# A change to a kernel

A Trainium2 kernel in Tile for eight cores. Each change is traced through the code before it is run; then its result is given, and at the end why.

## The inputs

From the reference program:

~~~python
D_MODEL = 1024
BATCH = 1
SEQ = 512
DEPTH = 1
CHUNK = 64
EPS = 1e-6
A_HEADS = 8
A_KV_HEADS = 2
A_HEAD_DIM = 64
A_GROUP = A_HEADS // A_KV_HEADS
A_WINDOW = 128
A_WINDOW_CHUNKS = A_WINDOW // CHUNK
REL_BUCKETS = 32
REL_MAX_DIST = 128
B_HEADS = 4
B_KEY_DIM = 128
B_VAL_DIM = 128
B_CONV = 4
B_CONV_CH = 2 * B_HEADS * B_KEY_DIM + B_HEADS * B_VAL_DIM
MEM_LEN = 256
X_HEADS = 4
X_HEAD_DIM = 128
N_GROUPS = 4
EXPERTS_PER_GROUP = 8
N_EXPERTS = N_GROUPS * EXPERTS_PER_GROUP
TOP_K_IN_GROUP = 2
D_EXPERT = 256
IN_SIZES = (A_HEADS * A_HEAD_DIM, A_KV_HEADS * A_HEAD_DIM, A_KV_HEADS * A_HEAD_DIM,
            B_HEADS * B_KEY_DIM, B_HEADS * B_KEY_DIM, B_HEADS * B_VAL_DIM, B_HEADS * B_VAL_DIM,
            B_HEADS, B_HEADS, D_MODEL, D_MODEL)
IN_COLS = sum(IN_SIZES)
kernel_name = "hybrid_swa_gdn_hmoe_block"
~~~

The reference program's inputs, by name, type and shape, before any split over the cores:

~~~text
x: bfloat16 [1, 512, 1024]
mem: bfloat16 [1, 256, 1024]
rel_bias_table: bfloat16 [32, 8]
norm_mix_g: bfloat16 [1, 1024]
w_in: bfloat16 [1, 1024, 4872]
a_sink: bfloat16 [1, 8]
b_conv_w: bfloat16 [1, 4, 1536]
b_A_log: bfloat16 [1, 4]
b_dt_bias: bfloat16 [1, 4]
b_norm_g: bfloat16 [1, 128]
w_up_a: bfloat16 [1, 512, 1024]
w_up_b: bfloat16 [1, 512, 1024]
w_out: bfloat16 [1, 1024, 1024]
norm_x_g: bfloat16 [1, 1024]
norm_mem_g: bfloat16 [1, 1024]
w_cq: bfloat16 [1, 1024, 512]
w_ck: bfloat16 [1, 1024, 512]
w_cv: bfloat16 [1, 1024, 512]
w_co: bfloat16 [1, 512, 1024]
norm_ffn_g: bfloat16 [1, 1024]
w_group_router: bfloat16 [1, 1024, 4]
b_group_router: bfloat16 [1, 4]
w_expert_router: bfloat16 [1, 1024, 32]
b_expert_router: bfloat16 [1, 32]
w_exp_gate: bfloat16 [1, 32, 1024, 256]
w_exp_up: bfloat16 [1, 32, 1024, 256]
w_exp_down: bfloat16 [1, 32, 256, 1024]
norm_final_g: bfloat16 [1024]
~~~

## The kernel

This version passes the check below. Parts that the changes do not touch are left out, as marked.

~~~python
import numpy as np
import ml_dtypes
import concourse.bass as bass
from concourse import mybir
BF = mybir.dt.bfloat16
F32 = mybir.dt.float32
AF = mybir.ActivationFunctionType
ALU = mybir.AluOpType
AX = mybir.AxisListType
ALLC = ("core_a", "core_b", "hbm")
GROUPS = [list(range(8))]
NEG = -30000.0
def input_shard_spec():
    return {
        "rel_bias_table": (None, ALLC),
        "a_sink": (None, ALLC),
        "b_A_log": (None, ("core_a", "core_b")),
        "b_dt_bias": (None, ("core_a", "core_b")),
        "w_ck": (None, None, ALLC),
        "w_cv": (None, None, ALLC),
        "w_exp_gate": (None, ALLC, None, None),
        "w_exp_up": (None, ALLC, None, None),
        "w_exp_down": (None, ALLC, None, None),
    }
_THR = [1, 2, 3, 4, 5, 6, 7, 8, 12, 16, 23, 32, 46, 64, 91]
def _bucket(rel):
    n = abs(rel)
    return (16 if rel > 0 else 0) + sum(n >= t for t in _THR)
def _consts():
    i = np.arange(128)
    r, c = i[:, None], i[None, :]
    same = (r // 64) == (c // 64)
    mats = {}
    mats["ident"] = np.eye(128)
    mats["ones"] = np.ones((128, 128))
    mats["U1"] = same & (r <= c)
    mats["SEL"] = same & (r > c)
    ch = np.zeros((128, 2))
    ch[:64, 0] = 1
    ch[64:, 1] = 1
    mats["CH"] = ch
    mats["MS"] = np.where(same & (r > c), 0.0, NEG)
    mats["MIT"] = np.where(same & (r <= c), 0.0, NEG)
    mats["D16"] = (r // 16) == (c // 16)
    mats["B32T"] = ((r // 32) == (c // 32)) & (r // 16 % 2 == 0) & (c // 16 % 2 == 1)
    mats["B64T"] = same & (r // 32 % 2 == 0) & (c // 32 % 2 == 1)
    mats["J"] = np.eye(128)[::-1]
    q = 127 - r
    j = np.arange(256)[None, :]
    kc = (j - 128) // 64
    qc = q // 64
    valid = (kc == qc) | (kc == qc - 1)
    mats["MR"] = np.where(valid, 0.0, NEG)
    oh = np.zeros((128, 384))
    for t in range(383):
        oh[_bucket(t - 255), t] = 1.0
    mats["OH"] = oh
    mats["FOLD"] = (r % 64) == (c % 64)
    mats["TRI"] = (r % 64) < (c % 64)
    mats["IOTA"] = np.tile(np.arange(1, 65)[None, :], (128, 1))
    offs, cols, o = {}, [], 0
    for k, m in mats.items():
        m = np.asarray(m, dtype=np.float32)
        offs[k] = (o, m.shape[1])
        cols.append(m)
        o += m.shape[1]
    return np.concatenate(cols, axis=1).astype(ml_dtypes.bfloat16), offs
def kernel(tc, ins, outs):
    import contextlib
    nc = tc.nc
    V, S, T, P, Y = nc.vector, nc.scalar, nc.tensor, nc.gpsimd, nc.sync
    out = outs[0]
    cnp, coff = _consts()
    cdram = nc.inline_tensor(cnp, name="k_consts")
    pid = nc.sync.partition_id()
    ppid = nc.gpsimd.partition_id()
    ds = bass.ds
    with contextlib.ExitStack() as st:
        pool = st.enter_context(tc.sbuf_pool(name="main", bufs=1))
        work = st.enter_context(tc.sbuf_pool(name="work", bufs=2))
        psum = st.enter_context(tc.psum_pool(name="ps", bufs=4))
        dram = st.enter_context(tc.tile_pool(name="dr", bufs=1, space=bass.MemoryType.DRAM))
        mst = st.enter_context(contextlib.ExitStack())
        cur = [mst.enter_context(tc.sbuf_pool(name="mix", bufs=1))]
        lvp = mst.enter_context(tc.sbuf_pool(name="lvp", bufs=12))
        tmp = mst.enter_context(tc.sbuf_pool(name="tmp", bufs=3))
        SH = {"x0": "s0", "AT": "s0", "x1": "s1", "GLI": "s1", "x2t": "s2", "R": "s2", "x3t": "s3", "kdz": "s3"}
        def tl(shape, dt=BF, name=None):
            return cur[0].tile(shape, dt, name=name, **({"tag": SH[name]} if name in SH else {}))
        def pl(shape, dt=BF, name=None, tag=None):
            return pool.tile(shape, dt, name=name, **({"tag": tag} if tag else {}))
        cnt = [0]
        def ps(shape=(128, 512), dt=F32, tag="a"):
            cnt[0] += 1
            return psum.tile(list(shape), dt, name=f"ps{cnt[0]}", tag=tag, bufs={"a": 4, "b": 2, "c": 2}[tag])
        def bc(ap, shape):
            return ap.to_broadcast(shape)
        x = ins["x"][0]
        xt = [tl([128, 1024], name=n) for n in ("x0", "x1", "x2t", "x3t")]
        cst = pl([128, cnp.shape[1]], name="cst")
        n1 = coff["MS"][0]
        rows = pl([64, 128], name="rows")
        V.memset(rows[:], 0.0)
        Y.dma_start(out=xt[0][:], in_=x[0:128, :])
        S.dma_start(out=cst[:, 0:n1], in_=cdram[:, 0:n1])
        for t in range(1, 4):
            Y.dma_start(out=xt[t][:], in_=x[t * 128:(t + 1) * 128, :])
        P.dma_start(out=rows[0:8, :], in_=ins["norm_mix_g"][0, :].rearrange("(a b) -> a b", b=128))
        phb = ppid // 2
        cw_ = ins["b_conv_w"][0]
        for j in range(3):
            P.dma_start(out=rows[40 + 4 * j:44 + 4 * j, :], in_=cw_[:, ds(phb * 128 + 512 * j, 128)])
        scl = tl([128, 4], name="scl")
        P.dma_start(out=scl[:, 1:2], in_=ins["b_A_log"][0, :].partition_broadcast(128))
        P.dma_start(out=scl[:, 2:3], in_=ins["b_dt_bias"][0, :].partition_broadcast(128))
        S.dma_start(out=cst[:, n1:], in_=cdram[:, n1:])
        def C(n, lo=0, hi=None):
            o, w = coff[n]
            hi = w if hi is None else hi
            return cst[:, o + lo:o + hi]
        ident = C("ident")
        hb = pid // 2
        win = ins["w_in"][0].rearrange("(k p) n -> p k n", p=128)
        wtm = tl([128, 8, 66], name="wtm")
        wk = tl([128, 8, 128], name="wk")
        wq = tl([128, 8, 128], name="wq")
        wv = tl([128, 8, 128], name="wv")
        wz = tl([128, 8, 128], name="wz")
        wsq = tl([128, 8, 64], name="wsq")
        wsk = tl([128, 8, 64], name="wsk")
        wg = tl([128, 8, 2, 128], name="wg")
        Y.dma_start(out=wtm[:, :, 64:65], in_=win[:, :, ds(hb + 2816, 1)])
        Y.dma_start(out=wtm[:, :, 65:66], in_=win[:, :, ds(hb + 2820, 1)])
        Y.dma_start(out=wtm[:, :, 0:64], in_=win[:, :, ds((pid // 4) * 64 + 640, 64)])
        Y.dma_start(out=wk[:], in_=win[:, :, ds(hb * 128 + 1280, 128)])
        Y.dma_start(out=wq[:], in_=win[:, :, ds(hb * 128 + 768, 128)])
        Y.dma_start(out=wv[:], in_=win[:, :, ds(hb * 128 + 1792, 128)])
# ... lines 138 to 143 left out
        P.dma_start(out=tabl[:], in_=ins["rel_bias_table"][:, :])
        P.dma_start(out=scl[:, 0:1], in_=ins["a_sink"][0, :].partition_broadcast(128))
        for i, n in ((1, "norm_x_g"), (2, "norm_mem_g"), (3, "norm_ffn_g")):
            P.dma_start(out=rows[i * 8:(i + 1) * 8, :], in_=ins[n][0, :].rearrange("(a b) -> a b", b=128))
        P.dma_start(out=rows[32:40, :], in_=ins["norm_final_g"][:].rearrange("(a b) -> a b", b=128))
        P.dma_start(out=rows[52:53, :], in_=ins["b_norm_g"][:, :])
# ... lines 150 to 179 left out
        for e in range(4):
            Y.dma_start(out=weg[:, e], in_=ins["w_exp_gate"][0, e].rearrange("(k p) n -> p k n", p=128))
        def const(val, name, p=128):
            t_ = pl([p, 1], F32, name=name)
            V.memset(t_[:], val)
            return t_
# ... lines 186 to 192 left out
        for i in range(14):
            T.matmul(pw[:], wz0[:, 0:128], wz0[:], start=True, stop=True)
        def gains(lo, hi, name):
            pt = ps([128, 64], BF, tag="b")
            T.transpose(pt[:], rows[:], ident[0:64, 0:64])
            c_ = pl([128, 64], F32, name=name)
            V.tensor_copy(c_[:, lo:hi], pt[:, lo:hi])
            return c_
# ... lines 201 to 204 left out
        def newton_rsqrt(dst, xv, n, scale, add, nm):
            v = work.tile([128, 8], F32, name="nv" + nm, tag="nv")
            V.tensor_scalar(v[:, 0:n], xv, scale, add, ALU.mult, ALU.add)
            y = work.tile([128, 8], F32, name="ny" + nm, tag="ny")
            t_ = work.tile([128, 8], F32, name="nt" + nm, tag="nt")
# ... lines 210 to 212 left out
            for it in range(3):
                V.tensor_tensor(t_[:, 0:n], y[:, 0:n], y[:, 0:n], ALU.mult)
                V.scalar_tensor_tensor(t_[:, 0:n], t_[:, 0:n], -0.5, v[:, 0:n], ALU.mult, ALU.mult)
                V.scalar_tensor_tensor(y[:, 0:n] if it < 2 else dst, t_[:, 0:n], 1.5, y[:, 0:n], ALU.add, ALU.mult)
            return v
        cg = gains(0, 8, "cg")
        def hnorm(src, t, dst, rs, g, tag):
            h = work.tile([128, 1024], BF, name="h", tag="h")
            V.tensor_scalar(h[:], src[:], rs, None, ALU.mult)
            pp = ps([128, 8, 128], BF, tag=tag)
            for k in range(8):
                T.transpose(pp[:, k, :], h[:, k * 128:(k + 1) * 128], ident)
            V.tensor_tensor(dst, pp[:], bc(g.unsqueeze(2), [128, 8, 128]), ALU.mult)
        def ssq(src, col, eng):
            junk = work.tile([128, 1024], BF, name="junk", tag="junk")
            if eng == "S":
                S.activation(junk[:], src[:], AF.Square, accum_out=ssx[:, col:col + 1])
            else:
                V.tensor_tensor_reduce(junk[:], src[:], src[:], 1.0, 0.0, ALU.mult, ALU.add, ssx[:, col:col + 1])
        for t in range(4):
            ssq(xt[t], t, "S" if t != 1 else "V")
            lnv = work.tile([128, 1], F32, name="lnv")
            S.activation(lnv[:], ssx[:, t:t + 1], AF.Ln, bias=eps[:], scale=1.0 / 1024)
# ... lines 236 to 241 left out
        for j in (1, 0, 2):
            P.tensor_tensor(dcv[:, j], bc(ident.unsqueeze(1), [128, 4, 128]),
                            bc(cols[:, 40 + 4 * j:44 + 4 * j].unsqueeze(2), [128, 4, 128]), ALU.mult)
        eA = tl([128, 1], F32, name="eA")
        S.activation(eA[:], scf[:, 1:2], AF.Exp)
        neA = tl([128, 1], F32, name="neA")
        V.tensor_scalar(neA[:], eA[:], -1.0, None, ALU.mult)
        def proj(w, tag, m=128):
            p_ = ps([m, 512], tag=tag)
            for k in range(8):
                T.matmul(p_[:], w(k), hT[:, k, :], start=(k == 0), stop=(k == 7))
            return p_
# ... lines 254 to 259 left out
        mab = tl([128, 4], F32, name="mab")
        V.tensor_single_scalar(mab[:], xa[:], 0.0, ALU.max)
        nab = tl([128, 4], F32, name="nab")
        V.scalar_tensor_tensor(nab[:], mab[:], -2.0, xa[:], ALU.mult, ALU.add)
# ... lines 264 to 266 left out
        NS = mybir.DependencyInfo(mybir.DependencyClass.NoSync, mybir.DependencyReason.DATA)
        def after(i, j):
            tc.add_manual_dep(i.ins, j.ins.name, NS, reason="act table order")
            return i
# ... lines 271 to 280 left out
        for nm, w, ci in (("k", wk, 1), ("q", wq, 0), ("v", wv, 2)):
# ... lines 282 to 284 left out
            if nm == "q":
                V.tensor_copy(raw[:, 4:516], p_[:])
            else:
                S.copy(raw[:, 4:516], p_[:])
            pc = ps(tag="a")
            for i in range(4):
                T.matmul(pc[:], dcv[:, ci, i, :], raw[:, 1 + i:513 + i], start=(i == 0), stop=(i == 3))
            th = tmp.tile([128, 512], BF, name=f"th{nm}", tag="t")
# ... lines 293 to 297 left out
        GU = tl([128, 4, 128], name="GU")
        GS = tl([128, 4, 128], name="GS")
# ... lines 300 to 312 left out
        pD = ps([128, 4, 128], tag="c")
        T.matmul(pD[:], C("U1"), GS[:], start=True, stop=False)
        T.matmul(pD[:], ident, bc(C("MS").unsqueeze(1), [128, 4, 128]), start=False, stop=True)
        dec = tl([128, 4, 128], name="dec")
        after(S.activation(dec[:], pD[:], AF.Exp), tblA)
        pDT = ps([128, 4, 128], tag="c")
        T.matmul(pDT[:], C("SEL"), GU[:], start=True, stop=False)
        T.matmul(pDT[:], ident, bc(C("MIT").unsqueeze(1), [128, 4, 128]), start=False, stop=True)
        decT = tl([128, 4, 128], name="decT")
        after(S.activation(decT[:], pDT[:], AF.Exp), tblA)
# ... lines 323 to 326 left out
        sqk = tmp.tile([128, 512], BF, name="sqk", tag="t")
# ... lines 328 to 350 left out
        for t in range(4):
            T.transpose(pLT[:, t, :], Lf[:, t, :], ident)
        def bm(n):
            return bc(C(n).unsqueeze(1), [128, 4, 128])
        N1 = tl([128, 4, 128], name="N1")
        V.tensor_tensor(N1[:], Lf[:], bm("D16"), ALU.mult)
        N1T = tl([128, 4, 128], name="N1T")
        V.tensor_tensor(N1T[:], pLT[:], bm("D16"), ALU.mult)
        def mm4(l, r):
            p_ = ps([128, 4, 128])
            for t in range(4):
                T.matmul(p_[:, t, :], l[:, t, :], r[:, t, :], start=True, stop=True)
            return p_
        def lv(nm):
            return lvp.tile([128, 4, 128], BF, name=nm, tag="lv")
        def evac(p_, nm, eng):
            d = lv(nm)
            if eng == "S":
                S.copy(d[:], p_[:])
            else:
                V.tensor_copy(d[:], p_[:])
            return d
        def evadd(p_, a, nm):
            d = lv(nm)
            V.tensor_tensor(d[:], p_[:], a[:], ALU.add)
            return d
# ... lines 377 to 379 left out
        N2T = evac(mm4(N1, N1T), "N2T", "V")
        P.tensor_tensor(X1[:], N1[:], bm("ident"), ALU.add)
        P.tensor_tensor(Y1[:], N1T[:], bm("ident"), ALU.add)
        LTs = tl([128, 4, 128], name="LTs")
        S.copy(LTs[:], pLT[:])
        N4 = evac(mm4(N2T, N2), "N4", "S")
        N4T = evac(mm4(N2, N2T), "N4T", "S")
# ... lines 387 to 411 left out
        GLI = tl([128, 8, 128], name="GLI")
        P.tensor_tensor(GLI[:], bc(ident.unsqueeze(1), [128, 8, 128]), bc(gcols[:, 8:16].unsqueeze(2), [128, 8, 128]), ALU.mult)
        R = tl([128, 4, 256], name="R")
        kdz = tl([128, 4, 2, 128], name="kdz")
        pk = ps([128, 4, 128], BF, tag="c")
        for t in range(4):
            T.transpose(pk[:, t, :], kT[:, t * 128:(t + 1) * 128], ident)
        pv = ps([128, 4, 128], BF, tag="c")
        for t in range(4):
            T.transpose(pv[:, t, :], vT[:, t * 128:(t + 1) * 128], ident)
        ktm = tl([128, 4, 128], name="ktm")
        S.copy(ktm[:], pk[:])
        vtm = tl([128, 4, 128], name="vtm")
        S.copy(vtm[:], pv[:])
        P.tensor_tensor(R[:, :, 0:128], vtm[:], bc(crv[:].unsqueeze(2), [128, 4, 128]), ALU.mult)
        P.tensor_tensor(R[:, :, 128:256], ktm[:], bc(crk[:].unsqueeze(2), [128, 4, 128]), ALU.mult)
        for j in range(2):
            P.tensor_tensor(kdz[:, :, j, :], ktm[:], bc(kds[:, :, j:j + 1], [128, 4, 128]), ALU.mult)
        qg = tl([128, 512], name="qg")
        P.tensor_tensor(qg[:], qT[:], gamB[:], ALU.mult)
# ... lines 432 to 441 left out
        p_ = proj(lambda k: wsq[:, k, :], "b", 64)
        aq = tl([64, 512], name="aq")
        S.activation(aq[:], p_[:], AF.Copy, scale=0.125)
        p_ = proj(lambda k: wsk[:, k, :], "b", 64)
# ... lines 446 to 451 left out
        bdr = dram.tile([1, 384], BF, name="bdr")
# ... lines 453 to 457 left out
        p_ = proj(lambda k: wz[:, k, :], "b")
        thz = tmp.tile([128, 512], BF, name="thz", tag="t")
        after(S.activation(thz[:], p_[:], AF.Tanh, scale=0.5), tblA)
        zz = tmp.tile([128, 512], BF, name="zz", tag="t")
# ... lines 462 to 468 left out
        for g in range(2):
            p_ = proj(lambda k: wg[:, k, g, :], "b")
            tg = tmp.tile([128, 512], BF, name="tg", tag="t")
# ... lines 472 to 483 left out
        PT_ = tl([128, 4, 2, 128], name="PT_")
        pya = ps([64, 512], tag="b")
        pes = tl([128, 4, 256], name="pes")
        for hf in range(2):
            p_ = ps([128, 2, 256], tag="c")
            for i in range(2):
                t = 2 * hf + i
                lo = 128 if t == 0 else 0
                T.matmul(p_[:, i, lo:], C("J"), rev[:, lo:], start=True, stop=False)
                T.matmul(p_[:, i, lo:], aq[:, t * 128:(t + 1) * 128], ak[:, t * 128 - 128 + lo:(t + 1) * 128], start=False, stop=True)
                V.reduce_max(mx[:, t:t + 1], p_[:, i, lo:], axis=AX.X)
            hs = slice(2 * hf, 2 * hf + 2)
            V.tensor_scalar(nmx[:, hs], mx[:, hs], scf[:, 0:1], -1.0, ALU.max, ALU.mult)
            for i in range(2):
                t = 2 * hf + i
                lo = 128 if t == 0 else 0
                after(S.activation(pes[:, t, lo:], p_[:, i, lo:], AF.Exp, bias=nmx[:, t:t + 1], accum_out=sm[:, t:t + 1]), tblA)
        V.tensor_scalar(es[:], nmx[:], scf[:, 0:1], None, ALU.add)
# ... lines 502 to 504 left out
        for t in range(4):
            lo = 128 if t == 0 else 0
            V.tensor_scalar(pes[:, t, lo:], pes[:, t, lo:], sm[:, t:t + 1], None, ALU.mult)
            i0 = 1 if t == 0 else 0
            ptp = ps([128, 2, 128], BF, tag="c")
            for i in range(i0, 2):
                T.transpose(ptp[:, i, :], pes[:, t, i * 128:(i + 1) * 128], ident)
            S.copy(PT_[:, t, i0:, :], ptp[:, i0:, :])
            for i in range(i0, 2):
                T.matmul(pya[:, t * 128:(t + 1) * 128], av[:, t - 1 + i, :], PT_[:, t, i, :], start=(i == i0), stop=(i == 1))
        senda = tl([64, 512], name="senda")
        S.copy(senda[:], pya[:])
        recva = pl([64, 8, 64], name="recva")
        with tc.collective(replica_groups=GROUPS, shared_outs=[recva[:]], sems=1) as cc:
# ... lines 519 to 531 left out
        AT = tl([128, 8, 128], name="AT")
        for hf in range(2):
            p_ = ps([128, 2, 256])
            for i in range(2):
                t = hf * 2 + i
                T.matmul(p_[:, i, :], wn[:, t, :], kdz[:, t].rearrange("p a b -> p (a b)"), start=True, stop=False)
                T.matmul(p_[:, i, :], ident, GLI[:, 2 * t:2 * t + 2, :].rearrange("p a b -> p (a b)"), start=False, stop=True)
            (S.copy if hf == 0 else V.tensor_copy)(AT[:, hf * 4:hf * 4 + 4, :].rearrange("p a b -> p (a b)"),
                                                   p_[:].rearrange("p a b -> p (a b)"))
        CT = tl([128, 4, 128], name="CT")
        p_ = ps([128, 4, 128])
        for t in range(4):
            T.matmul(p_[:, t, :], wn[:, t, :], aqkT[:, t, :], start=True, stop=False)
            T.matmul(p_[:, t, :], ident, qg[:, t * 128:(t + 1) * 128], start=False, stop=True)
        S.copy(CT[:], p_[:])
        Sn = [None]
        for n in range(7):
            p_ = ps([128, 128], tag="a")
            t, j = n // 2, n % 2
            T.matmul(p_[:], kdz[:, t, j, :], u0[:, t, :], start=True, stop=(n == 0))
            if n > 0:
                T.matmul(p_[:], AT[:, n, :], Sn[n][:], start=False, stop=True)
            s_ = tl([128, 128], name=f"S{n + 1}")
            V.tensor_copy(s_[:], p_[:])
# ... lines 556 to 561 left out
        for hf in range(2):
            cs_ = slice(hf * 256, hf * 256 + 256)
            po = ps([128, 256], tag="c")
            for tt in range(2):
                t = hf * 2 + tt
                T.matmul(po[:, tt * 128:(tt + 1) * 128], u0[:, t, :], aqkT[:, t, :], start=True, stop=False, skip_group_check=True)
                for j in range(2):
                    n = 2 * t + j
                    if n > 0:
                        T.matmul(po[:, (2 * tt + j) * 64:(2 * tt + j + 1) * 64], Sn[n][:], CT[:, t, j * 64:(j + 1) * 64], start=False, stop=True, skip_group_check=True)
            osq = tmp.tile([128, 256], BF, name="osq", tag="t")
            S.activation(osq[:], po[:], AF.Square)
            pn = ps([128, 256], tag="b")
            T.matmul(pn[:], C("ones"), sqq[:, cs_], start=True, stop=False)
            T.matmul(pn[:], C("ones"), osq[:], start=False, stop=True)
            lno = tmp.tile([128, 256], F32, name="lno", tag="t4")
            after(S.activation(lno[:], pn[:], AF.Ln, bias=epso[:], scale=1.0 / 128), tblB)
            ro = tmp.tile([128, 256], BF, name="ro", tag="t")
            after(S.activation(ro[:], lno[:], AF.Exp, scale=-0.5), tblB)
            oz = tmp.tile([128, 256], BF, name="oz", tag="t")
            V.tensor_tensor(oz[:], po[:], zg[:, cs_], ALU.mult)
            V.tensor_tensor(sendb[:, cs_], oz[:], ro[:], ALU.mult)
        with tc.collective(replica_groups=GROUPS, shared_outs=[recvb[:]], sems=1) as cc:
            inc = cc.remote_dma_broadcast_einops(recvb[:], sendb[:], remote_sem=cc.sems[0], rearrange="R p (S t) -> S p R t")
            cc.wait_inc(cc.sems[0], inc, acquire=[recvb[:]])
        mT = tl([128, 8, 256], name="mT")
        for t in range(2):
            ssq(memt[t], 4 + t, "V")
        newton_rsqrt(rsx[:, 4:6], ssx[:, 4:6], 2, 1.0 / 1024, 1e-6, "m")
        for t in range(2):
            hnorm(memt[t], t, mT[:, :, t * 128:(t + 1) * 128], rsx[:, 4 + t:5 + t], cols[:, 16:24], "b")
        kvs = tl([64, 256], name="kvs")
        p_ = ps([64, 256], tag="b")
        for k in range(8):
            T.matmul(p_[:], wck[:, k, :], mT[:, k, :], start=(k == 0), stop=(k == 7))
        V.tensor_copy(kvs[:], p_[:])
        p_ = ps([128, 2, 64], tag="b")
        for t in range(2):
            for k in range(8):
                T.matmul(p_[:, t, :], mT[:, k, t * 128:(t + 1) * 128], wcv[:, k, :], start=(k == 0), stop=(k == 7))
        vvs = tl([128, 2, 64], name="vvs")
        V.tensor_copy(vvs[:], p_[:])
        kg = dram.tile([8, 64, 256], BF, name="kg")
        vrec = pl([128, 2, 8, 64], name="vrec")
        with tc.collective(replica_groups=GROUPS, shared_outs=[kg[:], vrec[:]], sems=2) as cc:
            i1 = cc.remote_dma_broadcast_einops(kg[:], kvs[:], remote_sem=cc.sems[0], repeat="R p f -> S R p f")
            i2 = cc.remote_dma_broadcast_einops(vrec[:], vvs[:], remote_sem=cc.sems[1], repeat="R p i f -> S p i R f")
            cc.wait_inc(cc.sems[0], i1, acquire=[kg[:]])
            cc.wait_inc(cc.sems[1], i2, acquire=[vrec[:]])
        KT = pl([128, 4, 256], name="KT")
        P.dma_start(out=KT[:], in_=kg[:].rearrange("(h r) p f -> (r p) h f", r=2))
        xTo = pl([128, 8, 64], name="xTo")
        p_ = ps([128, 4, 128], BF, tag="b")
        for i in range(4):
            T.transpose(p_[:, i, :], xo[:, i * 128:(i + 1) * 128], ident)
        V.tensor_copy(xTo[:].rearrange("p (h i) t -> p i h t", h=2), p_[:].rearrange("p i (h t) -> p i h t", h=2))
        wrf = pl([128, 8, 36], F32, name="wrf")
        V.tensor_tensor(wrf[:], wr[:], bc(cols[:, 24:32].unsqueeze(2), [128, 8, 36]), ALU.mult)
        pA = ps([128, 8, 64], tag="b")
        for m in range(8):
            for r in range(8):
                T.matmul(pA[:, m, :], wupa[:, r, m * 128:(m + 1) * 128], recva[:, r, :], start=(r == 0), stop=(r == 7))
        ma = pl([128, 8, 64], name="ma")
        V.tensor_tensor(ma[:], pA[:], recvG[:, 0], ALU.mult)
        xoP = pl([128, 512], name="xoP")
        P.tensor_copy(xoP[:], xo[:])
        mst.close()
        cur[0] = st.enter_context(tc.sbuf_pool(name="late", bufs=1, reuse_waits="tile"))
        weu = tl([128, 4, 8, 256], name="weu")
        wed = tl([128, 4, 2, 1024], name="wed")
        for e in range(4):
            Y.dma_start(out=weu[:, e], in_=ins["w_exp_up"][0, e].rearrange("(k p) n -> p k n", p=128))
        for e in range(4):
            Y.dma_start(out=wed[:, e], in_=ins["w_exp_down"][0, e].rearrange("(k p) n -> p k n", p=128))
        mg = tl([128, 8, 64], name="mg")
        mb = tl([128, 8, 64], name="mb")
        for hf in range(2):
            ms = slice(hf * 4, hf * 4 + 4)
            pB = ps([128, 4, 64], tag="a")
            for m in range(4):
                for h in range(4):
                    T.matmul(pB[:, m, :], wupb[:, h, (hf * 4 + m) * 128:(hf * 4 + m + 1) * 128], recvb[:, 2 * h, :], start=(h == 0), stop=(h == 3))
            V.tensor_tensor(mb[:, ms], pB[:], recvG[:, 1, ms], ALU.mult)
            V.tensor_tensor(mg[:, ms], mb[:, ms], ma[:, ms], ALU.add)
        x1 = tl([128, 8, 64], F32, name="x1")
        p_ = ps([128, 8, 64], tag="a")
        for m in range(8):
            for k in range(8):
                T.matmul(p_[:, m, :], wout[:, k, m * 128:(m + 1) * 128], mg[:, k, :], start=(k == 0), stop=(k == 7))
        V.tensor_tensor(x1[:], p_[:], xTo[:], ALU.add)
        sq = tl([128, 8, 64], name="sq1")
        S.activation(sq[:], x1[:], AF.Square)
        xg = tl([128, 8, 64], name="xg1")
        V.tensor_tensor(xg[:], x1[:], bc(cols[:, 8:16].unsqueeze(2), [128, 8, 64]), ALU.mult)
        pn = ps([128, 64], tag="b")
        for k in range(8):
            T.matmul(pn[:], C("ones"), sq[:, k, :], start=(k == 0), stop=(k == 7))
        ln1 = tl([128, 64], F32, name="ln1")
        after(S.activation(ln1[:], pn[:], AF.Ln, bias=epsc[:], scale=128.0 / 1024), tblB)
        rs1 = tl([128, 64], F32, name="rs1")
        after(S.activation(rs1[:], ln1[:], AF.Exp, scale=-0.5), tblB)
        p_ = ps([128, 4, 64], tag="a")
        for m in range(4):
            for k in range(8):
                T.matmul(p_[:, m, :], wcq[:, k, m * 128:(m + 1) * 128], xg[:, k, :], start=(k == 0), stop=(k == 7))
        cq = tl([128, 4, 64], name="cq")
        V.tensor_tensor(cq[:], p_[:], bc(rs1[:].unsqueeze(1), [128, 4, 64]), ALU.mult)
        px = ps([128, 512], tag="c")
        T.matmul(px[:], ident, xoP[:], start=True, stop=False, skip_group_check=True)
        psc = ps([128, 2, 256], tag="a")
        for h in range(4):
            T.matmul(psc[(h // 2) * 64:(h // 2) * 64 + 64, h % 2, :], cq[:, h, :], KT[:, h, :], start=True, stop=True)
        for h in range(2):
            for k in range(8):
                T.matmul(px[h * 64:(h + 1) * 64, :], mg[:, k, :], wout[:, k, h * 512:(h + 1) * 512], start=False, stop=False, skip_group_check=True)
        cm = tl([128, 2], F32, name="cm")
        V.tensor_reduce(cm[:], psc[:], AX.X, ALU.max, negate=True)
        csm = tl([128, 2], F32, name="csm")
        ce = tl([128, 2, 256], name="ce")
        for h in range(2):
            after(S.activation(ce[:, h, :], psc[:, h, :], AF.Exp, bias=cm[:, h:h + 1], accum_out=csm[:, h:h + 1]), tblB)
        V.reciprocal(csm[:], csm[:])
        for h in range(2):
            V.tensor_scalar(ce[:, h, :], ce[:, h, :], csm[:, h:h + 1], None, ALU.mult)
        p_ = ps([128, 2, 2, 128], BF, tag="a")
        for h in range(2):
            for i in range(2):
                T.transpose(p_[:, h, i, :], ce[:, h, i * 128:(i + 1) * 128], ident)
        cT = tl([128, 2, 2, 128], name="cT")
        V.tensor_copy(cT[:], p_[:])
        p_ = ps([128, 4, 64], tag="a")
        for h in range(4):
            for i in range(2):
                T.matmul(p_[:, h, :], vrec[:, i, 2 * h:2 * h + 2, :].rearrange("p a b -> p (a b)"), cT[:, h % 2, i, (h // 2) * 64:(h // 2) * 64 + 64], start=(i == 0), stop=(i == 1))
        co = tl([128, 4, 64], name="co")
# ... lines 697 to 701 left out
        for h in range(2):
            for k in range(4):
                T.matmul(px[h * 64:(h + 1) * 64, :], co[:, k, :], wco[:, k, h * 512:(h + 1) * 512], start=False, stop=(k == 3), skip_group_check=True)
        x2 = tl([128, 8, 64], F32, name="x2")
        V.tensor_tensor(x2[:], p2[:], x1[:], ALU.add)
        ss2 = tl([128, 1], F32, name="ss2")
        sqj = tl([128, 512], name="sqj")
# ... lines 709 to 716 left out
        after(S.activation(rs2[:], ln2[:], AF.Exp, scale=-0.5), tblB)
        h3 = tl([128, 512], name="h3")
        V.scalar_tensor_tensor(h3[:], px[:], rs2[:], gF[:], ALU.mult, ALU.mult)
        p_ = ps([64, 36], tag="a")
        for k in range(8):
            T.matmul(p_[:], x2[:, k, :], wrf[:, k, :], start=(k == 0), stop=(k == 7))
        lg = tl([64, 36], F32, name="lg")
        V.scalar_tensor_tensor(lg[:], p_[:], rs2[0:64, :], rb[:], ALU.mult, ALU.add)
        ngm = tl([64, 1], F32, name="ngm")
        V.tensor_reduce(ngm[:], lg[:, 0:4], AX.X, ALU.max, negate=True)
        ge = tl([64, 4], F32, name="ge")
        gsum = tl([64, 1], F32, name="gsum")
        after(S.activation(ge[:], lg[:, 0:4], AF.Exp, bias=ngm[:], accum_out=gsum[:]), tblB)
        mk = tl([64, 4], F32, name="mk")
        V.tensor_scalar(mk[:], lg[:, 0:4], ngm[:], 0.0, ALU.add, ALU.is_lt)
        el = tl([64, 4, 8], F32, name="el")
        V.scalar_tensor_tensor(el[:], bc(mk[:].unsqueeze(2), [64, 4, 8]), -1e30, lg[:, 4:36].rearrange("p (a b) -> p a b", a=4), ALU.mult, ALU.add)
        elf = el[:].rearrange("p a b -> p (a b)")
        m8 = tl([64, 8], F32, name="m8")
        V.max(m8[:], elf)
        nm0 = tl([64, 1], F32, name="nm0")
        V.tensor_scalar(nm0[:], m8[:, 0:1], -1.0, None, ALU.mult)
        ex = tl([64, 32], F32, name="ex")
        after(S.activation(ex[:], elf, AF.Exp, bias=nm0[:]), tblB)
        e2 = tl([64, 1], F32, name="e2")
        lastB = after(S.activation(e2[:], m8[:, 1:2], AF.Exp, bias=nm0[:]), tblB)
        dn = tl([64, 1], F32, name="dn")
        V.scalar_tensor_tensor(dn[:], e2[:], 1.0, gsum[:], ALU.add, ALU.mult)
        V.reciprocal(dn[:], dn[:])
        sel = tl([64, 32], F32, name="sel")
        V.tensor_scalar(sel[:], elf, m8[:, 1:2], dn[:], ALU.is_ge, ALU.mult)
        cb = tl([64, 32], name="cb")
        V.tensor_tensor(cb[:], sel[:], ex[:], ALU.mult)
        tblC = after(S.preload_act_table_set("exp_and_others"), lastB)
        recv2 = tl([128, 8, 512], name="recv2")
        recvc = tl([128, 8, 4], name="recvc")
        with tc.collective(replica_groups=GROUPS, shared_outs=[recv2[:], recvc[:]], sems=2) as cc:
            i1 = cc.remote_dma_broadcast_einops(recv2[:], h3[:], remote_sem=cc.sems[0], repeat="R p f -> S p R f")
            i2 = 0
            for h in range(2):
                i2 += cc.remote_dma_broadcast_einops(recvc[h * 64:(h + 1) * 64], cb[:], remote_sem=cc.sems[1], rearrange="R p (S e) -> S p R e")
            cc.wait_inc(cc.sems[0], i1, acquire=[recv2[:]])
            cc.wait_inc(cc.sems[1], i2, acquire=[recvc[:]])
        mask = tl([128, 8, 4], name="mask")
        V.tensor_single_scalar(mask[:], recvc[:], 0.0, ALU.is_gt)
        pp = ps([128, 9, 4], tag="b")
        T.matmul(pp[:, 0:8, :], C("TRI")[0:64, :], mask[0:64], start=True, stop=False, skip_group_check=True)
        for r in range(8):
            T.matmul(pp[:, r + 1:, :], C("ones")[0:64, :], bc(mask[0:64, r:r + 1, :], [64, 8 - r, 4]), start=False, stop=(r == 7), skip_group_check=True)
        pos = tl([128, 8, 4], name="pos")
        V.scalar_tensor_tensor(pos[:], pp[:, 0:8, :], 1.0, mask[:], ALU.add, ALU.mult)
        posf = tl([128, 8, 4], F32, name="posf")
        most = tl([128, 1], I32, name="most")
        Pm = tl([128, 8, 4, 64], name="Pm")
        GT = tl([128, 8, 256], name="GT")
        cws = tl([128, 2], F32, name="cws")
        PTT = tl([128, 2, 512], name="PTT")
        Yb = tl([128, 2, 1024], name="Yb")
        hid = tl([128, 4, 2, 64], name="hid")
        the = [tl([128, 2, 128], name=f"the{j}") for j in range(2)]
        a1 = [tl([128, 2, 128], F32, name=f"a1{j}") for j in range(2)]
        part = tl([128, 8, 512], name="part")
        recv3 = tl([128, 8, 8, 64], name="recv3")
        tanhC = []
        def experts(first):
            for r in range(8):
                V.tensor_tensor(Pm[:, r], bc(C("IOTA").unsqueeze(1), [128, 4, 64]), bc(pos[:, r].unsqueeze(2), [128, 4, 64]), ALU.is_equal)
            if first:
                V.scalar_tensor_tensor(posf[:], pp[:, 0:8, :], 1.0, mask[:], ALU.add, ALU.mult)
                V.tensor_reduce(most[:], pp[:, 8, :], AX.X, ALU.max)
            pg = [ps([128, 2, 256], tag="a") for _ in range(4)]
            for r in range(8):
                for m in range(4):
                    for h in range(2):
                        hs = slice(h * 64, (h + 1) * 64)
                        T.matmul(pg[2 * h + m // 2][:, m % 2, :], recv2[hs, r, m * 128:(m + 1) * 128], Pm[hs, r].rearrange("p a b -> p (a b)"),
                                 start=(r == 0 and m % 2 == 0), stop=(r == 7), skip_group_check=True)
            for i in range(4):
                (S.copy if i % 2 == 0 else V.tensor_copy)(GT[:, 2 * i:2 * i + 2, :], pg[i][:])
            pcw = ps([128, 2, 4], tag="b")
            for j in range(2):
                for r in range(8):
                    T.matmul(pcw[:, j, :], Pm[0:64, r, 2 * j:2 * j + 2, :].rearrange("p a b -> p (a b)"), recvc[0:64, r, :], start=(r == 0), stop=(r == 7))
            pcf = pcw[:].rearrange("p a b -> p (a b)")
            V.tensor_scalar(cws[0:64, :], pcf[0:64, 0:7:6], 0.5, None, ALU.mult)
            V.tensor_scalar(cws[64:128, :], pcf[64:128, 1:8:6], 0.5, None, ALU.mult)
            ptt = ps([128, 2, 512], BF, tag="c")
            for j in range(2):
                for r in range(8):
                    T.transpose(ptt[:, j, r * 64:(r + 1) * 64], Pm[0:64, r, 2 * j:2 * j + 2, :].rearrange("p a b -> p (a b)"), ident[0:64, 0:64])
            S.copy(PTT[:], ptt[:])
            for j in range(2):
                pe_ = ps([128, 2, 4, 64], tag="b")
                for e2_ in range(2):
                    e = 2 * j + e2_
                    for m in range(4):
                        w = weg if m < 2 else weu
                        for k in range(8):
                            T.matmul(pe_[:, e2_, m, :], w[:, e, k, (m % 2) * 128:(m % 2 + 1) * 128], GT[:, k, e * 64:(e + 1) * 64], start=(k == 0), stop=(k == 7))
                gv = pe_[:, :, 0:2, :].rearrange("p e m s -> p e (m s)")
                uv = pe_[:, :, 2:4, :].rearrange("p e m s -> p e (m s)")
                th_i = S.activation(the[j][:], gv, AF.Tanh, scale=0.5)
                if first:
                    tanhC.append(after(th_i, tblC))
                V.scalar_tensor_tensor(a1[j][:], the[j][:], 1.0, gv, ALU.add, ALU.mult)
                V.tensor_tensor(hid[:, 2 * j:2 * j + 2].rearrange("p e m s -> p e (m s)"), a1[j][:], uv, ALU.mult)
                for c in range(2):
                    py = ps([128, 512], tag="a")
                    for e2_ in range(2):
                        e = 2 * j + e2_
                        for f in range(2):
                            T.matmul(py[e2_ * 64:(e2_ + 1) * 64, :], hid[:, e, f, :], wed[:, e, f, c * 512:(c + 1) * 512], start=(f == 0), stop=(f == 1), skip_group_check=True)
                    if c == 0:
                        S.activation(Yb[:, j, c * 512:(c + 1) * 512], py[:], AF.Copy, scale=cws[:, j:j + 1])
                    else:
                        V.tensor_scalar(Yb[:, j, c * 512:(c + 1) * 512], py[:], cws[:, j:j + 1], None, ALU.mult)
            for m in range(8):
                p_ = ps([128, 512], tag="a")
                for j in range(2):
                    T.matmul(p_[:], Yb[:, j, m * 128:(m + 1) * 128], PTT[:, j, :], start=(j == 0), stop=(j == 1))
                if not first:
                    V.tensor_tensor(part[:, m, :], p_[:], part[:, m, :], ALU.add)
                else:
                    (S.copy if m % 2 == 0 else V.tensor_copy)(part[:, m, :], p_[:])
        experts(True)
        nmost = nc.values_load(most[0:1, 0:1], min_val=0, max_val=512)
        with tc.If(nmost > 64):
            with tc.For_i(0, (nmost - 1) // 64):
                V.tensor_scalar(posf[:], posf[:], -64.0, None, ALU.add)
                V.tensor_copy(pos[:], posf[:])
                experts(False)
        tblD = S.preload_act_table_set("natural_log_exp_and_others")
        with tc.collective(replica_groups=GROUPS, shared_outs=[recv3[:]], sems=1) as cc:
            tot = 0
            for m in range(8):
                tot += cc.remote_dma_broadcast_einops(recv3[:, :, m, :], part[:, m, :], remote_sem=cc.sems[0], rearrange="R p (S t) -> S p R t")
            cc.wait_inc(cc.sems[0], tot, acquire=[recv3[:]])
        p_ = ps([128, 8, 64], tag="c")
        for r in range(8):
            T.matmul(p_[:], ident, recv3[:, r], start=(r == 0), stop=(r == 7))
        x3 = tl([128, 8, 64], F32, name="x3")
        V.tensor_tensor(x3[:], p_[:], x2[:], ALU.add)
        sq3 = tl([128, 8, 64], name="sq3")
        S.activation(sq3[:], x3[:], AF.Square)
        xg3 = tl([128, 8, 64], F32, name="xg3")
        V.tensor_tensor(xg3[:], x3[:], bc(cols[:, 32:40].unsqueeze(2), [128, 8, 64]), ALU.mult)
        pn = ps([128, 64], tag="b")
        for k in range(8):
            T.matmul(pn[:], C("ones"), sq3[:, k, :], start=(k == 0), stop=(k == 7))
        ln3 = tl([128, 64], F32, name="ln3")
        after(S.activation(ln3[:], pn[:], AF.Ln, bias=eps[:], scale=1.0 / 1024), tblD)
        rs3 = tl([128, 64], F32, name="rs3")
        after(S.activation(rs3[:], ln3[:], AF.Exp, scale=-0.5), tblD)
        yT = tl([128, 8, 64], name="yT")
        V.tensor_tensor(yT[:], xg3[:], bc(rs3[:].unsqueeze(1), [128, 8, 64]), ALU.mult)
        pt = ps([128, 512], BF, tag="c")
        for k in range(8):
            h = k // 4
            T.transpose(pt[h * 64:(h + 1) * 64, (k % 4) * 128:(k % 4 + 1) * 128], yT[:, k, :], ident)
        yo = tl([128, 512], name="yo")
        V.tensor_copy(yo[:], pt[:])
        recv4 = tl([128, 8, 512], name="recv4")
        with tc.collective(replica_groups=GROUPS, shared_outs=[recv4[:]], sems=1) as cc:
            inc = cc.remote_dma_broadcast_einops(recv4[:], yo[:], remote_sem=cc.sems[0], repeat="R p f -> S p R f")
            cc.wait_inc(cc.sems[0], inc, acquire=[recv4[:]])
        for h in range(2):
            (Y if h == 0 else S).dma_start(out=out[0].rearrange("(r p) (h f) -> h p r f", p=64, h=2)[h], in_=recv4[h * 64:(h + 1) * 64])
~~~

## The check

Each version is built for the chip and then run in the instruction-level simulator with its race detector on. The run must end, and the outputs must be finite and agree with the reference within bounds. A version can fail by a data race, a semaphore race, a deadlock, NaN or inf, wrong values, a read of memory that it has not written, or a refusal by the build. The simulator fills memory that was never written with NaN and refuses most reads of bytes that still belong to an earlier tile. Tile gives a tile its slot at its first write; tiles of one tag take their slots in the order in which the code first writes them, while other ready work may be reordered; a deadlock over slots is found when the kernel is built.

## Change 1, to the kernel above

~~~diff
--- before.py
+++ after.py
@@ -84,7 +84,8 @@
         cur = [mst.enter_context(tc.sbuf_pool(name="mix", bufs=1))]
         lvp = mst.enter_context(tc.sbuf_pool(name="lvp", bufs=12))
         tmp = mst.enter_context(tc.sbuf_pool(name="tmp", bufs=3))
-        SH = {"x0": "s0", "AT": "s0", "x1": "s1", "GLI": "s1", "x2t": "s2", "R": "s2", "x3t": "s3", "kdz": "s3"}
+        SH = {"x0": "s0", "AT": "s0", "x1": "s1", "GLI": "s1", "x2t": "s2", "R": "s2", "x3t": "s3", "kdz": "s3",
+              "xa1": "v0", "x3": "v0", "sq1": "v1", "sq3": "v1", "xg1": "v2", "yT": "v2", "h3": "v3", "yo": "v3"}
         def tl(shape, dt=BF, name=None):
             return cur[0].tile(shape, dt, name=name, **({"tag": SH[name]} if name in SH else {}))
         def pl(shape, dt=BF, name=None, tag=None):
@@ -627,6 +628,8 @@
         P.tensor_copy(xoP[:], xo[:])
         mst.close()
         cur[0] = st.enter_context(tc.sbuf_pool(name="late", bufs=1, reuse_waits="tile"))
+        xtra = tl([128, 8, 512], name="xtra")
+        P.memset(xtra[:], 0.0)
         weu = tl([128, 4, 8, 256], name="weu")
         wed = tl([128, 4, 2, 1024], name="wed")
         for e in range(4):
@@ -643,7 +646,7 @@
                     T.matmul(pB[:, m, :], wupb[:, h, (hf * 4 + m) * 128:(hf * 4 + m + 1) * 128], recvb[:, 2 * h, :], start=(h == 0), stop=(h == 3))
             V.tensor_tensor(mb[:, ms], pB[:], recvG[:, 1, ms], ALU.mult)
             V.tensor_tensor(mg[:, ms], mb[:, ms], ma[:, ms], ALU.add)
-        x1 = tl([128, 8, 64], F32, name="x1")
+        x1 = tl([128, 8, 64], F32, name="xa1")
         p_ = ps([128, 8, 64], tag="a")
         for m in range(8):
             for k in range(8):
@@ -764,7 +767,7 @@
         for r in range(8):
             T.matmul(pp[:, r + 1:, :], C("ones")[0:64, :], bc(mask[0:64, r:r + 1, :], [64, 8 - r, 4]), start=False, stop=(r == 7), skip_group_check=True)
         pos = tl([128, 8, 4], name="pos")
-        V.scalar_tensor_tensor(pos[:], pp[:, 0:8, :], 1.0, mask[:], ALU.add, ALU.mult)
+        V.scalar_tensor_tensor(pos[:], pp[:, 0:8, :], 41.0, mask[:], ALU.add, ALU.mult)
         posf = tl([128, 8, 4], F32, name="posf")
         most = tl([128, 1], I32, name="most")
         Pm = tl([128, 8, 4, 64], name="Pm")
@@ -778,12 +781,10 @@
         part = tl([128, 8, 512], name="part")
         recv3 = tl([128, 8, 8, 64], name="recv3")
         tanhC = []
-        def experts(first):
+        def slots():
             for r in range(8):
                 V.tensor_tensor(Pm[:, r], bc(C("IOTA").unsqueeze(1), [128, 4, 64]), bc(pos[:, r].unsqueeze(2), [128, 4, 64]), ALU.is_equal)
-            if first:
-                V.scalar_tensor_tensor(posf[:], pp[:, 0:8, :], 1.0, mask[:], ALU.add, ALU.mult)
-                V.tensor_reduce(most[:], pp[:, 8, :], AX.X, ALU.max)
+        def experts(first):
             pg = [ps([128, 2, 256], tag="a") for _ in range(4)]
             for r in range(8):
                 for m in range(4):
@@ -832,19 +833,29 @@
                         V.tensor_scalar(Yb[:, j, c * 512:(c + 1) * 512], py[:], cws[:, j:j + 1], None, ALU.mult)
             for m in range(8):
                 p_ = ps([128, 512], tag="a")
+                onS = first and m % 3 == 2
                 for j in range(2):
-                    T.matmul(p_[:], Yb[:, j, m * 128:(m + 1) * 128], PTT[:, j, :], start=(j == 0), stop=(j == 1))
-                if not first:
-                    V.tensor_tensor(part[:, m, :], p_[:], part[:, m, :], ALU.add)
+                    T.matmul(p_[:], Yb[:, j, m * 128:(m + 1) * 128], PTT[:, j, :], start=(j == 0), stop=(j == 1 and not onS))
+                if onS:
+                    T.matmul(p_[:], ident, xtra[:, m, :], start=False, stop=True)
+                    S.copy(part[:, m, :], p_[:])
                 else:
-                    (S.copy if m % 2 == 0 else V.tensor_copy)(part[:, m, :], p_[:])
-        experts(True)
+                    V.tensor_tensor((part if first else xtra)[:, m, :], p_[:], xtra[:, m, :], ALU.add)
+        mo_ = tl([128, 1], F32, name="mo_")
+        V.tensor_reduce(mo_[:], pp[:, 8, :], AX.X, ALU.max)
+        V.tensor_scalar(most[:], mo_[:], 40.0, None, ALU.add)
+        slots()
         nmost = nc.values_load(most[0:1, 0:1], min_val=0, max_val=512)
         with tc.If(nmost > 64):
+            V.scalar_tensor_tensor(posf[:], pp[:, 0:8, :], 41.0, mask[:], ALU.add, ALU.mult)
             with tc.For_i(0, (nmost - 1) // 64):
                 V.tensor_scalar(posf[:], posf[:], -64.0, None, ALU.add)
                 V.tensor_copy(pos[:], posf[:])
+                slots()
                 experts(False)
+            V.scalar_tensor_tensor(pos[:], pp[:, 0:8, :], 41.0, mask[:], ALU.add, ALU.mult)
+            slots()
+        experts(True)
         tblD = S.preload_act_table_set("natural_log_exp_and_others")
         with tc.collective(replica_groups=GROUPS, shared_outs=[recv3[:]], sems=1) as cc:
             tot = 0
~~~

### Trace

1. The hunks in order.
 - `SH` gains four pairs: `xa1`/`x3`, `sq1`/`sq3`, `xg1`/`yT` and `h3`/`yo`, under tags v0 to v3.
 - `xtra`, [128, 8, 512] bf16, is the first tile of `late` and is zeroed on GpSimd.
 - `x1` is now named `xa1`.
 - `pos` gets offset 41 instead of 1.
 - `experts` loses the `Pm` build (now `slots()`) and the writes of `posf` and `most`.
 - The tail of `experts` adds `xtra`. For m = 2 and 5 of the first form it does so by an identity matmul.
 - `mo_` feeds `most`, the overflow loop runs before `experts(True)`, and `pos` and `Pm` are rebuilt after the loop.

2. Shared tags: does a later tile land on bytes still wanted?
 - v0: `x1` is F32 [128,8,64], last read in print by `V.tensor_tensor(x2[:], p2[:], x1[:], ALU.add)`. `x3` has the same shape and is written after `recv3`.
 - v1: `sq1` is read by the `pn` matmuls, and `sq3` comes at the end.
 - v2: `xg1` is read by the `wcq` matmuls, and `yT` is later. Both are bf16 [128,8,64].
 - v3: `h3` is the source of the broadcast into `recv2`, and `yo` is written after `recv3` has arrived. Each peer sends its `part` only after `experts`, which needs its `recv2`, which includes this core's `h3`. So the read of `h3` precedes the write of `yo` through waits.
 - Lines 697 to 701 and 709 to 716 are left out, but they stand before `recv2` and so before every second tile.

3. `xtra`: who writes it before the first read? `P.memset(xtra[:], 0.0)` covers all 8 KiB per partition. The target is SBUF, which GpSimd may write. Its bytes lie over former `mix` tiles, whose readers are all traced before `mst.close()`. The memset therefore waits only on earlier work, and no printed reader of those tiles depends on a later GpSimd instruction. Growth is 8 KiB, less 2 + 1 + 1 + 1 KiB saved by sharing, so about 3 KiB. The total cannot be formed from the printed lines.

4. Positions by hand. `pp[:, 0:8]` is the count of earlier picks, so the first token of an expert gets 41 and the 24th gets 64. With count c, `most` = c + 40. For c = 32, `most` = 72, the branch is taken, and (72 - 1)//64 = 1 trip.
 - In the trip `posf` becomes (rank + 41) - 64, so tokens 25 to 32 (65 to 72) become 1 to 8. Earlier tokens become -23 to 0 and unpicked ones -64, none of which equals an IOTA value of 1 to 64.
 - For c = 24, `most` = 64, there is no branch, and all 24 fit.
 - For c = 88, `most` = 128 and 127//64 = 1 trip, covering up to 128. For c = 89, `most` = 129 gives 2 trips. Every position is covered once.

5. Does bf16 `pos` break the match? Integers to 256 are exact in bf16. A larger value rounds to something still above 64, so it matches nothing in the plain pass. In the loop the subtraction is on F32 `posf`, and `V.tensor_copy(pos[:], posf[:])` rounds only afterwards. Values of 1 to 64 are exact.

6. `most`: `V.tensor_reduce(mo_[:], pp[:, 8, :], AX.X, ALU.max)` reads one PSUM input into F32 SBUF, and the next line adds 40 and writes I32. Both are legal VectorE forms, and the integers are small. `pp[:, 8]` gets every r, since `pp[:, r + 1:]` reaches index 8 each time. `max_val=512` would be exceeded only for a count above 472 of 512 tokens on one expert. With two picks spread over 32 experts the mean is 32, so that bound is remote.

7. The sum. In the loop `first` is False, `onS` is False, and each m does `xtra = p_ + xtra`, so trips accumulate and `part` is untouched. In `experts(True)`, m = 0, 1, 3, 4, 6, 7 take `part = p_ + xtra` on VectorE. For m = 2 and 5, j = 0 starts, j = 1 has stop False, and `T.matmul(p_[:], ident, xtra[:, m, :], start=False, stop=True)` adds identity times `xtra` over the same 512 columns. That is one bank with one `first_mm`, which fits the Trainium skill's PSUM page on accumulation. Without the branch `xtra` is zero, and all eight m are written either way.

8. `pp` now lives longer: `V.scalar_tensor_tensor(pos[:], pp[:, 0:8, :], 41.0, ...)` stands after the loop, while tag "b" has two banks. Can the loop starve? Inside, `pcw`, `pe_` for j = 0 and `pe_` for j = 1 want "b", and one bank is left. `pcw` is freed by the two `cws` writes, which need nothing later. `pe_` of j = 0 is freed by `the`, `a1` and `hid`, again before j = 1. Each need is met by earlier work, so one bank costs only overlap. Slots come from a free pool, so `pp`'s bank is not handed out.

9. Tiles first written inside the branch: `posf`, `GT`, `cws`, `PTT`, `Yb`, `hid`, `the`, `a1`. Would `experts(True)` read stale parts? It rewrites `GT` (four pairs), `cws` (both halves), `PTT`, `hid` (both j) and `Yb` (both c) before use. `posf` is written before the `For_i` that changes it and is not read outside. `Pm` is first written by the outer `slots()`, and rebuilt after the loop from fresh `pos`. Each such tile is alone on its tag. How the slot wait of a first write inside a conditional is carried to code after it is builder behaviour that cannot be read here.

10. Activation tables. `tblD` formerly stood behind the `If`. It now follows `experts(True)` in one stretch, with no printed edge from `tanhC`, so it could move ahead of a Tanh. The Trainium skill's ScalarE page states that a function absent from the active set gives garbage, but also that a back-end pass places a load before each activation needing one. A move then costs time, not values. `after(th_i, tblC)` now reaches over the `If` to an earlier instruction, a backward edge in program order that cannot form a cycle.

11. Cores may take different trip counts, but no collective or remote send lies in the branch, so only arrival at `recv3` differs. The first PE use of `weu` and `wed` moves into the loop. Their loads were issued far earlier, and the dependency is tracked data. `newton_rsqrt` is partly left out and unchanged.

12. Weighing. Arithmetic, coverage, tag sharing and the "b" banks all close. The riskiest access is the read of `pp` after the loop, closed by the sequential freeing of `pcw` and `pe_` in the other bank. The remaining doubt is first writes inside the branch (a build refusal or an unordered write) and the unsummed 3 KiB. A pass is forecast.

Verdict before the run: it passes the check (chance of passing: 75 in 100).

### Result

The version deadlocked.

~~~text
concourse.bass_interp.DeadlockException: Deadlock detected!
Tile ps94_1597 (needed by I-1483, BassTileLoopBlock from kernel.py::851) is waiting for a slot of tag 'b' of pool 'ps' (bufs=2); only 1 of that tag's slots is held (by ps89_1430), but this control-flow block can't start until as many are free as its body uses.
If the tiles on a line above must be live at the same time, raise bufs= for their tag or give some of them another tag.
Core 0, ins I-1826, InstTensorScalarPtr from kernel.py::856 deadlocked waiting for instruction I-1520, InstTensorTensor from kernel.py::786 to complete in instruction I-1826
Core 0, ins I-1826, InstTensorScalarPtr from kernel.py::856 deadlocked waiting for instruction I-1517, InstTensorTensor from kernel.py::786 to complete in instruction I-1826
Core 0, ins I-1826, InstTensorScalarPtr from kernel.py::856 deadlocked waiting for instruction I-1516, InstTensorCopy from kernel.py::853 to complete in instruction I-1826
Core 0, ins I-1827, InstTensorTensor
~~~

## Trying a fix

The message names the loop block at line 851, the `For_i`. It waits for tag 'b' of pool 'ps' (bufs=2), of which `ps89_1430` holds one slot. Its body takes `pcw` and two `pe_` from 'b', so it uses both slots, and this block starts only when both of them are free. Step 8 let the body recycle one bank, which this rule forbids. The holder must be `pp`: the change made line 856, behind the loop, read `pp[:, 0:8, :]`. That read waits for the loop's line 853 and `slots()` at 786, and the loop waits for the release of `pp`. The message is cut after I-1827. A repair must end every read of `pp` before the `If`, whose own block includes the `posf` read. Saving the positions in SBUF does so; PSUM has no spare bank, as 4 + 2 + 2 are taken.

~~~diff
--- before.py
+++ after.py
@@ -847,6 +847,8 @@
         slots()
         nmost = nc.values_load(most[0:1, 0:1], min_val=0, max_val=512)
+        V.scalar_tensor_tensor(posf[:], pp[:, 0:8, :], 41.0, mask[:], ALU.add, ALU.mult)
+        posk = tl([128, 8, 4], name="posk")
+        V.tensor_copy(posk[:], pos[:])
         with tc.If(nmost > 64):
-            V.scalar_tensor_tensor(posf[:], pp[:, 0:8, :], 41.0, mask[:], ALU.add, ALU.mult)
             with tc.For_i(0, (nmost - 1) // 64):
                 V.tensor_scalar(posf[:], posf[:], -64.0, None, ALU.add)
@@ -854,5 +856,5 @@
                 slots()
                 experts(False)
-            V.scalar_tensor_tensor(pos[:], pp[:, 0:8, :], 41.0, mask[:], ALU.add, ALU.mult)
+            V.tensor_copy(pos[:], posk[:])
             slots()
         experts(True)
~~~

All reads of `pp`, for `pos`, `posf` and `mo_`, now precede the `If`, so both 'b' slots can be free when either block starts. `posk` holds the bf16 values of the first `slots()`, so the rebuilt `Pm` is the same. It costs 64 bytes per partition. Tags 'a' and 'c' have no printed tile live across the branch. Doubts left are first writes inside the branch, the SBUF total and the unpinned `tblD`; a pass is likelier than not. Chance of passing: 82 in 100.

The patched version passed the check.

The pass confirms that ending the reads of `pp` before the `If` cures the fault for the check; nothing was run on a chip. It gives up `pp`'s rebuild for a 64-byte copy, and the `posf` write and the `posk` copy now run whether or not the branch is taken. "A repair must end every read of `pp` before the `If`" is too strong: the printed body takes one "c" tile, `ptt`, of two slots, so `pp` on tag "c" is another place, untested. Neither hunk was tested alone.

## Why change 1 failed

The rule comes from the message: this control-flow block, the loop at line 851, can't start until as many slots of tag 'b' are free as its body uses. In the original kernel the last reads of `pp` stood inside `experts(True)`, ahead of the `If`, so its bank could be released before the block was admitted.

On a chip. The build stops while the instructions are being ordered, so no program exists and nothing reaches a chip.

The trace in hindsight. Step 8 found the right place and closed it wrongly: "Each need is met by earlier work, so one bank costs only overlap." It assumed that a loop body takes banks one tile at a time, as straight code does.

The printed code gave the count in `"b": 2`, and the order in the later line, which rewrites the `pos` that the body writes and reads and so cannot move ahead of the loop. "`pp`'s bank is not handed out" was true, and was the obstacle itself.

Step 12 repeated the error by naming the read of `pp` as closed, and put its remaining doubt on first writes inside the branch and on space. The patched version keeps those first writes, except that of `posf`, which it moves ahead of the `If`, and adds 64 bytes, and it passed. The arithmetic of steps 4 to 7 recounts correctly.

To carry over. When a change makes a tile live across a control-flow block in Tile whose body does not use that tile and itself first writes all the tiles of that tag that it uses, count the slots of its tag that the body uses against those left free at the block's start, since the block needs them all free before it starts. Then check whether the tile's later reader can run before the block or must follow something the body writes.
